# A change to a kernel

A Trainium2 kernel in raw Bass. Each change is traced through the code before it is run; then its result is given, and at the end why.

## The inputs

From the reference program:

~~~python
D_MODEL = 1024
BATCH = 1
SEQ = 512
DEPTH = 2
BLOCK = 128
EPS = 1e-6
HEAD_DIM = 64
SB_HEADS = 8
SW_HEADS = 8
SW_KV_HEADS = 2
SW_GROUP = SW_HEADS // SW_KV_HEADS
WINDOW = 128
SB_WIDTH = SB_HEADS * HEAD_DIM
SW_Q_WIDTH = SW_HEADS * HEAD_DIM
SW_KV_WIDTH = SW_KV_HEADS * HEAD_DIM
EVEN_SPLITS = [SB_WIDTH, SB_WIDTH, SB_WIDTH, SW_Q_WIDTH, SW_KV_WIDTH, SW_KV_WIDTH]
EVEN_IN_WIDTH = sum(EVEN_SPLITS)
EVEN_OUT_WIDTH = SB_WIDTH + SW_Q_WIDTH
REL_BUCKETS = 32
REL_MAX_DIST = 128
MLA_HEADS = 16
MLA_NOPE_DIM = 64
MLA_ROPE_DIM = 32
MLA_V_DIM = 64
MLA_Q_RANK = 384
MLA_KV_RANK = 256
MLA_DOWN_WIDTH = MLA_Q_RANK + MLA_KV_RANK + MLA_ROPE_DIM
ROPE_THETA = 10000.0
FFN_HIDDEN = -(-8 * D_MODEL // (3 * 256)) * 256
N_EVEN = (DEPTH + 1) // 2
N_ODD = DEPTH // 2
F32 = jnp.float32
DEPTH_2 = 1
MIX_DIM = D_MODEL
RWKV_HEADS = 8
RWKV_HEAD_DIM = 64
RWKV_DIM = RWKV_HEADS * RWKV_HEAD_DIM
LORA_W = 64
LORA_A = 64
LORA_G = 128
DIFF_HEADS = 4
DIFF_HEAD_DIM = 64
Q_BLOCK = 128
def setup_inputs(seed=0):
    out = dict(first_inputs(seed))
    for name, value in second_inputs(seed + 1).items():
        if name != "x":
            out[name + "_2"] = value
    return out
def setup_inputs(seed=0):
    import zlib
    import numpy as np
    out = dict(_drawn_inputs(seed))
    spreads = {}
    factors = {'even_sinks': 2.958,
     'mla_q_norm': 8.0,
     'mla_kv_norm': 7.014,
     'k_k_2': 8.0,
     'ln_x_b_2': 5.959,
     'lambda_q1_2': 4.301,
     'lambda_k1_2': 4.157,
     'lambda_q2_2': 5.789,
     'conv_b_2': 3.486}
    for name, (base, spread) in spreads.items():
        noise = np.random.default_rng([zlib.crc32(name.encode()), seed]).standard_normal(out[name].shape)
        drawn = base * np.exp(spread * noise) if base else spread * noise
        out[name] = __import__('jax').numpy.asarray(drawn.astype(out[name].dtype))
    for name, factor in factors.items():
        out[name] = (out[name] * factor).astype(out[name].dtype)
    return out
~~~

## The kernel

This version passes the check below. Parts that the changes do not touch are left out, as marked.

~~~python
from contextlib import ExitStack
import math
import numpy as np
import concourse.bass as bass
from concourse import mybir
F32 = mybir.dt.float32
F32R = mybir.dt.float32r
BF16 = mybir.dt.bfloat16
I32 = mybir.dt.int32
ACT = mybir.ActivationFunctionType
ALU = mybir.AluOpType
AX = mybir.AxisListType
P = 128
SEQ = 512
# ... lines 15 to 24 left out
CH = 64
NCH = SEQ // CH
# ... lines 27 to 29 left out
CONST_COLS = {}
def constants():
# ... lines 32 to 34 left out
    def put(name, a):
        full = np.zeros((P, a.shape[1]), np.float32)
        full[: a.shape[0]] = a
        at = sum(c.shape[1] for c in cols)
# ... lines 39 to 137 left out
def build(nc, d, out, scratch, stages):
# ... lines 139 to 142 left out
    for n, (name, tiles) in enumerate(NORMS):
# ... lines 144 to 155 left out
    with ExitStack() as ctx:
# ... lines 157 to 160 left out
        banks = ctx.enter_context(nc.psum_tensor("banks", [P, 8 * 512], F32))
        bank = [banks[:, 512 * i:512 * (i + 1)] for i in range(8)]
# ... lines 163 to 178 left out
        ARENA = 101 * 256
        with nc.sbuf_tensor("under_arena", [P, ARENA], F32R) as under_arena:
            pass
        arena = sb("arena", [P, ARENA])
        def C(name):
            at, n = CONST_COLS[name]
            return con[:, at:at + n]
        ident = C("ident")
        taken = [0]
        def region(n, *shape):
            a = arena[:, taken[0]:taken[0] + n]
            taken[0] += n
            assert taken[0] <= ARENA, taken[0] * 4
            if len(shape) == 2:
                return a.rearrange("p (a b) -> p a b", b=shape[1])
            if len(shape) == 3:
                return a.rearrange("p (a b c) -> p a b c", b=shape[1], c=shape[2])
            if len(shape) == 4:
                return a.rearrange("p (a b c e) -> p a b c e", b=shape[1], c=shape[2], e=shape[3])
            return a
# ... lines 199 to 325 left out
        rw_vbd = sem("rw_vbd")
        rw_bq = sem("rw_bq")
        rw_al = sem("rw_al")
        rw_a2 = sem("rw_a2")
        pe_link = sem("pe_link")
        rw_am = sem("rw_am")
        rw_turn = sem("rw_turn")
        rw_tok = sem("rw_tok")
# ... lines 334 to 337 left out
        rw_p = sem("rw_p")
        rw_pc = sem("rw_pc")
        rw_u = sem("rw_u")
        rw_uc = sem("rw_uc")
        rw_s = sem("rw_s")
        rw_st = sem("rw_st")
        rw_y = sem("rw_y")
# ... lines 345 to 353 left out
        NS = region(1024, 2, 512)
# ... lines 355 to 365 left out
        Pm = arena[:, base0:base0 + 4 * 512].rearrange("p (a b) -> p a b", b=512)
        base1 = taken[0]
# ... lines 368 to 383 left out
        Pw = arena[:, base0:base0 + 4 * 516].rearrange("p (a k s) -> p a k s", a=4, k=2)
        Sw = arena[:, sb_at:sb_at + 2 * 516].rearrange("p (a k s) -> p a k s", a=2, k=2)
        PTw = arena[:, sb_at + 3072:sb_at + 3072 + 4 * 512].rearrange("p (a b) -> p a b", b=512)
        QL_AT = [sb_at + 1280 + 512 * t for t in range(3)] + [1280]
        SBL_AT = [sb_at + 3072 + 1280 * i for i in range(3)] + [otok_at]
        def sb_tile(n, lower=False):
            at = (qa_at, ka_at)[n // 4] + 512 * (n % 4)
            if lower:
                at = QL_AT[n] if n < 4 else base0 + 512 * (n - 4)
            return slice(at, at + SEQ)
# ... lines 394 to 408 left out
        own_hi, own_lo = (under_arena[:, base1 + UW * i:base1 + UW * (i + 1)] for i in range(2))
        gain_row = arena[:, fin_at:fin_at + D]
        fin = arena[:, fin_at + D:fin_at + D + ST * D].rearrange("p (a n) -> p a n", n=D)
        early_hi, early_lo = (under_arena[:, at:at + 1024].rearrange("p (a b) -> p a b", b=512) for at in early_at)
        taken[0] = base1
# ... lines 414 to 418 left out
        PTm = arena[:, latent_at:latent_at + 4 * 512].rearrange("p (a b) -> p a b", b=512)
# ... lines 420 to 426 left out
        taken[0] = base1
        rr = region(4 * SEQ, 4, SEQ)
        sgw = region(4 * SEQ, 4, SEQ)
        kk = region(4 * SEQ, 4, SEQ)
        vv = region(4 * SEQ, 4, SEQ)
        aa = region(4 * SEQ, 4, SEQ)
        lora1 = region(SEQ)
        decay = region(4 * 4 * NCH, 4, 4, NCH)
        base2 = taken[0]
        qd = region(8 * SEQ, 8, SEQ)
        kd = region(8 * SEQ, 8, SEQ)
        vd = [NTMP[:, 0, :]] + [region(512) for _ in range(3)]
        taken[0] -= 3 * 512
        lamv = posb
# ... lines 441 to 446 stand in the diff
        resets = NS[:, 0, :]
        taken[0] = base0
        RT = region(5 * 512, 5, 512)
        sq_acc2, rstd1 = RT[:, 0, :], RT[:, 1, :]
        shift = RT[:, 2:5, :]
        raw_a, raw_b = (w_raw[:, (first["mix_out"] + i) % 2, :] for i in range(2))
        Ak = raw_a.rearrange("p (a b) -> p a b", b=CH)
        Asub = raw_b[:, 0:1024].rearrange("p (a b) -> p a b", b=BL)
        XTs = raw_b[:, 1024:2048].rearrange("p (a b) -> p a b", b=BL)
        Xs = Asub
        Xc = XTs
        otok_d = under_split[:, 6144:8192].rearrange("p (a b) -> p a b", b=512)
        outer = NS.rearrange("p a b -> p (a b)")
# ... lines 460 to 466 stand in the diff
        AR = region(1024, 2, 2, 4 * CH)
        S = region(512, 2, 4, CH)
        XTbd = [x.rearrange("p (a b) -> p a b", b=P) for x in (under_split[:, 4096:6144], late_xt)]
        Pn, U = (NS[:, i, 0:4 * CH].rearrange("p (a b) -> p a b", b=CH) for i in range(2))
        taken[0] = base0
        Aq = region(NCH * 4 * BL, NCH * 4, BL)
        bonus_in = region(4 * CH, 4, CH)
        VAtok = region(1024, 2, 2, 4, CH)
# ... lines 475 to 483 left out
        wneg, wsum, wrinv = (small[:, at:at + 8].rearrange("p (a k) -> p a k", k=2) for at in (90, 106, 188))
# ... lines 485 to 505 left out
        def rwkv_tile(j):
            if j >= 12:
                return (lora0, lora1)[j - 12]
            return (rr, kk, vv)[j // 4][:, j % 4, :]
        c0 = vcol["conv_w_2"]
        def V3(i, c, tap, half):
            at = c0 + 44 * tap + 22 * half + c
            return vec[:, bass.ds(i * 2 + at, 1)]
        def VB(i, c, half):
            at = vcol["conv_b_2"] + 22 * half + c
            return vec[:, bass.ds(i * 2 + at, 1)]
# ... lines 517 to 590 left out
        def units_read():
# ... lines 592 to 594 left out
            for u, (stage, _) in enumerate(units):
# ... lines 596 to 599 left out
                elif stage.endswith("_down") and ffn_name in hid_base:
# ... lines 601 to 635 left out
            return x[:, 0:2 * P * tiles].rearrange("p (k s) -> p k s", k=2)
        def chunk(n):
            return slice(n * CH, (n + 1) * CH)
        def base_of(h):
# ... lines 640 to 647 stand in the diff
            return x.rearrange("p (a b) -> p a b", a=4)
        def compact(b, at=0):
            return pairs(bank[b][:, at:at + 4 * CH])
        def two_banks(b, at=0):
            both = banks[:, 512 * b:512 * (b + 2)].rearrange("p (e x) -> p e x", e=2)
            return both[:, :, at:at + 2 * CH].rearrange("p e (a d) -> p a e d", a=2)
        def by_pair(x):
            return x.rearrange("p (a e) d -> p a e d", a=2)
        def feature_blocks(x):
            return x.rearrange("p (a b) -> p a b", b=P)
        def token_major(half, t):
# ... lines 659 to 664 stand in the diff
            return bank[6 if c else 7][:, 0:4 * BL]
        inv = nc.dram_tensor("inverse_blocks", (3, P, BL * BL), F32, kind="Internal").ap()
        VAR, GATE = (4, 5), (6, 7)
        CENTRE = (4, 5, 7, 4)
        ABANK = (7, 5, 7, 6)
        PRE = (4, 5, 7, 4, 5, 7, 4, 5)
        TURN_BANK = (0, 1, 0, 1, 6, 7, 0, 1)
        EVEN_OUT = ((0, 7), (2, 2), (1, 7), (3, 2))
# ... lines 673 to 676 left out
        SBOFF = {0: 0, 1: 512, 3: 896, 2: 1024}
# ... lines 678 to 684 left out
        def _(sp):
# ... lines 686 to 734 left out
            while u < NU:
# ... lines 736 to 745 left out
                elif stage.startswith("ffn"):
# ... lines 747 to 756 left out
                else:
# ... lines 758 to 760 left out
                    if u == first["mix_out"] + 1:
                        sp.wait_ge(rw_t, NCH)
# ... lines 763 to 775 left out
        def _(pool):
# ... lines 777 to 807 left out
            for s in stages:
# ... lines 809 to 815 left out
                if s == "ffn2":
                    sum_squares("post")
                    at = vcol["ln_ffn_post_2"]
                    gains = d["vec_rows"][at:at + KT, :].rearrange("a p -> (a p)").unsqueeze(0)
# ... lines 820 to 830 left out
                if s == "mix2":
# ... lines 832 to 841 left out
                    for t in range(4):
# ... lines 843 to 845 left out
                        link(pool.tensor_tensor(kk[:, t, :], kk[:, t, :], RT[:, 3, :], ALU.mult))
                        pool.tensor_tensor(kk[:, t, :], kk[:, t, :], RT[:, 2, :], ALU.mult).then_inc(rw_rk, 1)
# ... lines 848 to 875 left out
                    def bonus(c):
                        if c >= 1:
                            pool.wait_ge(rw_a2, 2 * c)
                        r_k = V("r_k_2", 0, 4).unsqueeze(2).broadcast_to([P, 4, CH])
                        link(pool.tensor_tensor(bonus_in, KRr[:, :, chunk(c)], kk[:, :, chunk(c)], ALU.mult))
                        pool.tensor_tensor(bonus_in, bonus_in, r_k, ALU.mult).then_inc(rw_bq, 1)
# ... lines 882 to 889 stand in the diff
                            m = pool.tensor_copy(Aq[quarter(2 * h), 4 * first:4 * last, :],
                                                 Ak[quarter(2 * h), 4 * first:4 * last, quarter(1)])
                            if h == 0:
# ... lines 893 to 899 left out
                    inner_rows(1, NCH)
                    pool.wait_ge(rw_al, 2)
                    for c in range(1, NCH):
# ... lines 903 to 905 left out
        def _(act):
# ... lines 907 to 913 left out
            def split(u):
# ... lines 915 to 919 left out
                for to, frm in split_pieces(u, w_raw, w_hi):
                    last = act.activation(to, frm, ACT.Copy)
# ... lines 922 to 930 left out
            def high(name, p):
                k = tile_at(name, p)
                act.wait_ge(*x_ready(name, p))
                act.activation(XH[:, k, :], X[:, k, :], ACT.Copy, scale=gain_of(name, k)).then_inc(norm_hi, 1)
# ... lines 935 to 942 left out
            def up_split():
# ... lines 944 to 946 left out
                act.activation(w_hi[:, u % 2, :], w_raw[:, u % 2, :], ACT.Copy).then_inc(w_hi_ready, 1)
            def turned_kept(k):
                act.wait_ge(turned, 10 + k + 1)
                act.activation(X[:, k, :], bank[TURN_BANK[k]][:, :], ACT.Copy).then_inc(turned_out, 1)
            def own_split(u):
                act.wait_ge(w_loaded[u % 2], 16 * (u // 2 + 1))
                act.wait_ge(gn_out, 4)
                act.wait_ge(rw_yc, NCH)
                act.activation(own_hi, w_raw[:, u % 2, :], ACT.Copy).then_inc(w_hi_ready, 1)
# ... lines 956 to 959 left out
            def attention(name, between=lambda n: None):
                A = ATT[name]
                groups, g0, h0 = A["list"], A["g0"], A["h0"]
                def evacuate(n):
# ... lines 964 to 969 left out
                    act.activation(PTb[:, g % 2, lo:hi], bank[3 + g % 2][:, lo:hi], ACT.Copy).then_inc(at_pt, 1)
# ... lines 971 to 988 left out
            def latent_attention(half):
                A = ATT[f"mla{half}"]
                groups, g0 = A["list"], A["g0"]
                def evacuate(n):
# ... lines 993 to 998 left out
                    act.activation(PTm[:, g % 4, lo:hi], bank[3 + g % 2][:, lo:hi], ACT.Copy).then_inc(at_pt, 1)
                def pair_high(p):
                    act.wait_ge(at_o, g0 + 6 * p + 6)
                    pp = 4 * half + p
                    act.activation(latent_pair(pp)[0], bank[5 + pp % 2][:, :], ACT.Copy).then_inc(ot_hi, 1)
# ... lines 1004 to 1021 left out
            def banded_attention():
                def evacuate(n):
# ... lines 1024 to 1027 left out
                    act.activation(PTw[:, n % 4, 0:2 * P * tiles], bank[n % 2][:, 0:2 * P * tiles],
                                   ACT.Copy).then_inc(wn_pt, 1)
# ... lines 1030 to 1048 left out
            def even_out_high(m):
                t, at = EVEN_OUT[m]
                act.wait_ge(wn_o, 8 if m < 2 else 16)
                act.activation(XH[:, 4 + t, :], bank[at][:, :], ACT.Copy).then_inc(ot_hi, 1)
# ... lines 1053 to 1062 left out
            def query_key_high(n):
                act.wait_ge(lin_free, lin_base["even"] + n + 1)
                act.activation(under_arena[:, sb_tile(n)], arena[:, sb_tile(n, True)], ACT.Copy).then_inc(sb_round, 1)
# ... lines 1066 to 1087 left out
            def out_pair(t):
# ... lines 1089 to 1091 left out
                act.activation(sb_out(t)[0], bank[SBOUT][:, :], ACT.Copy).then_inc(sb_ohi, 1)
# ... lines 1093 to 1107 left out
            def even():
                high("even", 0)
                act.wait_ge(w_first, 16)
                act.activation(w_hi[:, 0, 0:1024], w_raw[:, 0, 0:1024], ACT.Copy).then_inc(w_hi_ready, 1)
# ... lines 1112 to 1114 left out
                act.activation(w_hi[:, 0, 1024:2048], w_raw[:, 0, 1024:2048], ACT.Copy).then_inc(w_hi_ready, 1)
# ... lines 1116 to 1136 left out
            def ffn_hidden_split(s, u0, j):
                for c in range(2):
                    k = 2 * j + c
                    to = XH[:, k % 4, :] if j else early_hi[:, c, :]
                    act.activation(to, hid[:, k, :], ACT.Copy).then_inc(hs_hi, 1)
            def ffn(s):
# ... lines 1143 to 1145 left out
                def up_high(i, last=False):
# ... lines 1147 to 1151 left out
                    act.activation(w_hi[:, (u0 + 1) % 2, :], w_raw[:, (u0 + 1) % 2, :], ACT.Copy).then_inc(w_hi_ready, 1)
                def body(i):
# ... lines 1154 to 1165 left out
                    else:
                        act.wait_ge(w_loaded[u0 % 2], i * 16 + 16 * (u0 // 2 + 2))
                        act.wait_ge(g_ready, i * 2 + (h0 + 2))
                        act.activation(w_hi[:, u0 % 2, :], w_raw[:, u0 % 2, :], ACT.Copy).then_inc(w_hi_ready, 1)
# ... lines 1170 to 1198 left out
                with act.Fori(0, 4) as i:
                    for c in range(2):
# ... lines 1201 to 1203 left out
                        act.activation(w_hi[:, slot, :], w_raw[:, slot, :], ACT.Copy).then_inc(w_hi_ready, 1)
                        for e in range(2):
                            act.activation(XH[:, 2 * c + e:2 * c + e + 1, :],
                                           hid[:, bass.ds(i * 4 + (4 + 2 * c + e), 1), :], ACT.Copy).then_inc(hs_hi, 1)
# ... lines 1208 to 1227 left out
            def mla():
# ... lines 1229 to 1241 left out
                for k in range(3):
                    act.wait_ge(xh_free, xh_freed["mla"] + k + 1)
                    act.activation(XH[:, k, :], cq[:, k, :], ACT.Copy, scale=gain_of("q", k)).then_inc(norm_hi, 1)
                reciprocal_root("q", to=rstd1)
                L += 6
                for half in range(2):
                    for u in tok_units(f"mla_q{half}"):
                        split(u + 1)
                        for t in range(4):
                            h = 4 * (u - first[f"mla_q{half}"]) + t
                            act.wait_ge(lin_ready, L + h + 1)
                            act.activation(qc[0:64, h, :], bank[(L + h) % 4][0:64, :], ACT.Copy).then_inc(lin_act, 1)
# ... lines 1254 to 1256 left out
                        if half == 0 and u == first["mla_q0"]:
                            for i in range(2):
                                act.wait_ge(kv_normed, i + 1)
                                act.wait_ge(xh_free, xh_freed["mla"] + 3 + i + 1)
                                act.activation(XH[:, 3 + i, :], cq[:, 3 + i, :], ACT.Copy).then_inc(norm_hi, 1)
                    L += 8
                    for u in tok_units(f"mla_kv{half}"):
                        split(u + 1)
                        for t in range(4):
                            act.wait_ge(lin_ready, L + t + 1)
                            act.activation(kc[0:64, 2 * t, :], bank[(L + t) % 4][0:64, :], ACT.Copy).then_inc(lin_act, 1)
                    if half == 0:
                        act.wait_ge(krope_ready, 1)
                        act.activation(kc[64:128, :, :], krope[64:128, :].unsqueeze(1).broadcast_to([64, 8, SEQ]),
                                       ACT.Copy).then_inc(krope_spread, 1)
# ... lines 1272 to 1274 left out
            def mix2():
# ... lines 1276 to 1300 left out
                for t in range(4):
# ... lines 1302 to 1305 left out
                    act.activation(aa[:, t, :], bank[PRE[2 * t + 1]][:, :], ACT.Sigmoid,
                                   bias=V("w_iclr0_2", t)).then_inc(rw_sig, 1)
                exp_and_log()
                for t in range(4):
                    if t >= 1:
                        act.wait_ge(rw_keys, t)
                    act.activation(RT[:, 1, :], kk[:, t, :], ACT.Square, scale=V("k_k_2", t)).then_inc(rw_sqs, 1)
                    if t >= 1:
                        act.wait_ge(rw_rk, t)
                    act.activation(RT[:, 3, :], aa[:, t, :], ACT.Identity, scale=V("k_a_2", t),
# ... lines 1316 to 1328 left out
                act.activation(fac[:, :, 0:NCH - 1], facl[:, :, 0:NCH - 1], ACT.Exp, scale=-DS)
                act.wait_ge(rw_rk, 4)
                attention("diff")
                def off_diagonal(c):
                    act.wait_ge(rw_t, c + 1)
                    if c >= 1:
                        act.wait_ge(rw_xx, c)
                    for h in range(2):
                        r = quarter(2 * h + 1)
                        m = act.activation(Toff[r, :, :], pairs(off_block(c)[r, :]), ACT.Copy, scale=-1.0)
                    m.then_inc(rw_tl, 1)
                def values_by_token(c):
                    act.wait_ge(rw_turn, 2 * c + 1)
                    if c >= 2:
                        act.wait_ge(rw_y, c - 1)
                    act.activation(VAtok[:, c % 2, :, :, :].rearrange("p a t d -> p (a t d)"), bank[6][:, :],
# ... lines 1345 to 1357 stand in the diff
                off_diagonal(0)
                for c in range(NCH):
                    act.wait_ge(rw_p, 2 * c + 1)
                    if c >= 1:
                        act.wait_ge(rw_u, c)
                    act.activation(by_pair(Pn), two_banks(0), ACT.Copy, scale=-1.0).then_inc(rw_pc, 1)
# ... lines 1364 to 1381 stand in the diff
                        act.wait_ge(gn_var, t - 1)
                    act.activation(NS[:, t % 2, :], vv[:, t, :], ACT.Square).then_inc(gn_sq, 1)
                def group_rstd(t):
                    act.wait_ge(gn_var, t + 1)
# ... lines 1386 to 1390 left out
                def group_high(t):
                    act.wait_ge(gn_out, t + 1)
                    act.activation(XH[:, t, :], Xi[:, t % 2, :], ACT.Copy).then_inc(gn_hi, 1)
                act.wait_ge(rw_yc, NCH)
# ... lines 1395 to 1416 left out
        def _(dve):
# ... lines 1418 to 1523 left out
            def even_out_low(m):
                t, at = EVEN_OUT[m]
# ... lines 1526 to 1534 left out
            def two_parts(h, piece):
# ... lines 1536 to 1538 left out
                at, to = sp_high[h % 2] + lo, SBL_AT[h % 4] + lo
                link(dve.tensor_copy(under_arena[:, at:at + n], SBL[h % 4][:, lo:lo + n]))
                dve.tensor_tensor(under_arena[:, to:to + n], SBL[h % 4][:, lo:lo + n],
                                  under_arena[:, at:at + n].bitcast(F32), ALU.subtract).then_inc(sb_sp, 1)
# ... lines 1543 to 1571 left out
            def even():
# ... lines 1573 to 1587 left out
                for u in tok_units("even_qkv"):
# ... lines 1589 to 1624 left out
                    if j == 0:
# ... lines 1626 to 1633 left out
                        at = vcol["final_norm"]
                        dve.tensor_scalar(gain1c, vec[:, at:at + KT], 1.0 / 32, None, ALU.mult)
                        at2 = vcol["ln_attn_pre_2"]
                        dve.tensor_tensor(gain12, vec[:, at:at + KT], vec[:, at2:at2 + KT], ALU.mult).then_inc(gains_ready, 1)
# ... lines 1638 to 1966 left out
            def mix2():
# ... lines 1968 to 2011 left out
                def value(j):
                    at = 256 * (j // 4)
# ... lines 2014 to 2103 left out
            def rwkv_chunks():
                incl, strict = (C(n).unsqueeze(1).broadcast_to([P, 4, CH]) for n in ("incl", "strict"))
                def by_keys(c):
                    dve.wait_ge(rw_a2, 2 * c + 1)
                    by_key = pairs(bank[4][:, :])
                    dve.tensor_tensor(KV[:, c % 2, :, :], by_key[:, :, CH:2 * CH], strict, ALU.mult)
                    dve.tensor_tensor(pairs(AR[:, c % 2, 1, :]), by_key[:, :, 0:CH], incl, ALU.mult).then_inc(rw_am, 1)
                def by_rates(c):
                    dve.wait_ge(rw_a2, 2 * c + 2)
                    dve.tensor_tensor(pairs(AR[:, c % 2, 0, :]), compact(5), incl, ALU.mult)
                    y = vv[:, :, chunk(c)]
                    dve.wait_ge(rw_vbd, c + 1)
                    dve.tensor_tensor(y, y, compact(5, 4 * CH), ALU.mult).then_inc(rw_am, 1)
# ... lines 2117 to 2127 left out
                def added(c):
                    dve.wait_ge(rw_y, c + 1)
# ... lines 2130 to 2143 left out
                for c in range(NCH):
                    if c >= 1:
                        added(c - 1)
                    if c + 1 < NCH:
# ... lines 2148 to 2150 left out
                        dve.wait_ge(rw_s, c + 1)
                        if c == 0:
                            dve.tensor_tensor(by_pair(new), two_banks(2), by_pair(rate), ALU.mult).then_inc(rw_st, 1)
# ... lines 2154 to 2160 left out
            def group_norm():
# ... lines 2162 to 2174 left out
                dve.wait_ge(rw_yc, NCH)
# ... lines 2176 to 2187 left out
            dve.tensor_copy(identR[:, :], ident).then_inc(setup_ready, 1)
# ... lines 2189 to 2194 left out
        def _(pe):
# ... lines 2196 to 2456 left out
            def z(t):
# ... lines 2458 to 2460 left out
                for piece, keys in enumerate(((1, 3, 2), (0,))):
                    if t >= 1:
                        pe.wait_ge(sb_w, 4 * t - 1 + piece)
                    for j in keys:
                        bk, c = SBANK[j]
                        for i, (k, q) in enumerate(((kh, qh), (kh, ql), (kl, qh))):
                            for e in range(2):
                                pe.matmul(bank[SBSET[e][bk]][:, c:c + SEQ - P * j], k[side(e), P * j:P * (j + 1)],
                                          q[side(e), P * j:SEQ], start=(j != 3 and i == 0), stop=True,
                                          skip_group_check=True)
# ... lines 2471 to 2476 left out
            def suffix(h):
                for piece, keys in enumerate(((3, 2, 1), (0,))):
                    pe.wait_ge(sb_sp, 2 * h + piece + 1)
                    for j in keys:
                        bk, c = SBANK[j]
                        o = bank[SBSET[h % 2][bk]]
                        for e in range(3, j - 1, -1):
                            n, at = SEQ - P * e, SBOFF[e]
# ... lines 2485 to 2568 left out
                        def part(k, t, i):
                            w, x = ((hi, XH), (hi, XL), (lo, XH))[i]
                            return pe.matmul(bank[t][:, :], w[:, k, P * t:P * (t + 1)], x[:, k, :],
                                             start=(k == 0 and i == 0), stop=(k == KT - 1 and i == 2))
# ... lines 2573 to 2877 left out
            def value_mean(t):
# ... lines 2879 to 2882 left out
                pe.matmul(bank[CENTRE[t]][:, :], C("half_ones"), vv[:, t, :], start=True, stop=True).then_inc(rw_vm, 1)
# ... lines 2884 to 2898 left out
                pe.matmul(bank[7][:, :], C("half_ones"), RT[:, 1, :], start=True, stop=True).then_inc(rw_sum, 1)
            def inner(i):
                if i == 1:
# ... lines 2902 to 2910 stand in the diff
            def fill(n, b=1):
                for _ in range(n):
                    pe.matmul(bank[b][:, :], ident, con[:, 0:512], start=True, stop=True)
# ... lines 2914 to 2986 stand in the diff
                    pe.wait_ge(rw_al, min(c, 1) + 1)
                    if c == 0:
                        pe.wait_ge(inv_back, 128)
                    else:
                        pe.wait_ge(rw_xt, c)
                    for t in range(4):
                        for h in range(2):
                            m = pe.matmul(off_block(c)[quarter(2 * h + 1), part(t, BL)], Aq[quarter(2 * h), 4 * c + t, :],
                                          Xc[quarter(2 * h), 4 * c + t, :], start=True, stop=True)
                    m.then_inc(rw_t, 1)
                def inverse(c):
# ... lines 2998 to 3000 left out
                    for t in range(4):
                        for h in range(2):
                            r = quarter(2 * h + 1)
                            m = pe.matmul(inverse_block(c)[quarter(2 * h), part(t, BL)], Toff[r, t, :], XT(c)[r, t, r],
                                          start=True, stop=True)
                    m.then_inc(rw_xx, 1)
                def diff_out(t):
                    pe.wait_ge(ot_ready, t + 1)
                    for i in range(ST):
                        m = pe.transpose(bank[t][:, P * i:P * (i + 1)], otok_d[:, i, P * t:P * (t + 1)], ident)
                    m.then_inc(ot_turned, 1)
                def diff_kept(t):
# ... lines 3013 to 3147 stand in the diff
                u = first["mix_out"]
                hi, lo = wv(u, 256, KT)
                def gate(t):
                    if t >= 2:
# ... lines 3152 to 3169 left out
                pe.wait_ge(rw_yc, NCH)
# ... lines 3171 to 3189 left out
            for j in range(3):
                m = pe.transpose(bank[0][:, P * j:P * (j + 1)], vrow[:, j, :], ident)
# ... lines 3192 to 3218 left out
~~~

## The check

Each version is built for the chip and then run in the instruction-level simulator with its race detector on. The run must end, and the outputs must be finite and agree with the reference within bounds. A version can fail by a data race, a semaphore race, a deadlock, NaN or inf, wrong values, a read of memory that it has not written, or a refusal by the build. The simulator fills memory that was never written with NaN and refuses most reads of bytes that still belong to an earlier tile. The race detector takes semaphore waits and drains, with what follows from them, as order. Queue order serves between TensorE's matmuls and transposes, except in the row-tile case below; on another engine it does not order a compute instruction's write after an earlier compute instruction's read, whatever the distance. It also counts as data races, when nothing orders them, two engines on one PSUM bank and 32-partition quadrant, reads included; two matmuls from different row tiles of one tiling mode into one bank and quadrant; and two Pool instructions in which different Q7 cores both read or both write the same 16 partitions, the cores being counted from each operand's start partition. A wait on an engine's compute instruction covers its earlier compute instructions. Most reads of SBUF or PSUM bytes last written under another tensor's name are refused, padding included.

## Change 1, to the kernel above

~~~diff
--- before.py
+++ after.py
@@ -441,6 +441,7 @@
         odt = rstd.rearrange("p (a b) -> p a b", b=P)
         KRr, KRk = rr, sgw
         KRrk = arena[:, base1:base1 + 8 * SEQ].rearrange("p (a t s) -> p a t s", a=2, t=4)
+        KVA = arena[:, base1 + 8 * SEQ:base1 + 20 * SEQ].rearrange("p (a t s) -> p a t s", a=3, t=4)
         lora0 = NS[:, 1, :]
         cmid, cend, fac, facl = (decay[:, i, :, :] for i in range(4))
         wup = NTMP
@@ -460,7 +461,7 @@
         taken[0] = base2
         KV = region(512, 2, 4, CH)
         KKtok = region(512, 2, 4, CH)
-        Vc = region(4 * CH, 4, CH)
+        Tc = region(3 * 4 * CH, 3, 4 * CH)
         Toff = region(4 * BL, 4, BL)
         taken[0] = base2 + 4096
         late_xt = region(2048)
@@ -640,8 +641,10 @@
             return 64 * (h % 2)
         def side(h):
             return slice(CH * h, CH * (h + 1))
-        def token_side(t, r):
-            return side((r + t) % 2)
+        def token_side(t):
+            return side(t % 2)
+        def token_slot(t, r):
+            return 2 * (t // 2) + r
         def quarter(q):
             return slice(BL * q, BL * (q + 1))
         def pairs(x):
@@ -659,6 +662,8 @@
             return X[:, 4 * half:4 * half + 4, P * t:P * (t + 1)]
         def XT(c):
             return XTbd[c // 4][:, 4 * (c % 4):4 * (c % 4) + 4, :]
+        def turned_keys(c):
+            return pairs(bank[0][:, 4 * CH:8 * CH] if c else bank[3][:, 0:4 * CH])
         def off_block(c):
             return bank[0][:, 4 * BL:8 * BL] if c else bank[7][:, 0:4 * BL]
         def inverse_block(c):
@@ -882,8 +887,8 @@
                         pool.wait_ge(rw_bq, c + 1)
                     def value_rows(c):
                         if c >= 1:
-                            pool.wait_ge(rw_turn, 2 * c - 1)
-                        pool.tensor_copy(Vc, vv[:, :, chunk(c)]).then_inc(rw_vbd, 1)
+                            pool.wait_ge(rw_turn, 2 * c)
+                        pool.tensor_copy(Tc.rearrange("p a (t s) -> p a t s", t=4), KVA[:, :, :, chunk(c)]).then_inc(rw_vbd, 1)
                         pool.wait_ge(rw_vbd, c + 1)
                     def inner_rows(first, last):
                         for h in range(2):
@@ -1345,13 +1350,14 @@
                                    ACT.Copy).then_inc(rw_tok, 1)
                 def keys_by_token(c):
                     act.wait_ge(rw_turn, 2 * c + 2)
-                    act.activation(by_pair(KKtok[:, c % 2, :, :]), two_banks(2, 2 * CH), ACT.Copy).then_inc(rw_tok, 1)
+                    act.activation(KKtok[:, c % 2, :, :], turned_keys(c), ACT.Copy).then_inc(rw_tok, 1)
                 def diff_out(t):
                     act.wait_ge(ot_turned, turn_base["mix2"] + t + 1)
                     act.activation(XH[:, 4 + t, :], bank[t][:, :], ACT.Copy, scale=subg).then_inc(ot_hi, 1)
                 act.wait_ge(sub_sum, 1)
                 link(act.activation(ssd, ssd, ACT.Ln, scale=1.0 / 128, bias=epsb[:, 1:2]))
                 act.activation(ssd, ssd, ACT.Exp, scale=-0.5).then_inc(sub_rstd, 1)
+                keys_by_token(0)
                 values_by_token(0)
                 diff_out(0)
                 diff_out(1)
@@ -1364,18 +1370,15 @@
                     if c == 0:
                         diff_out(2)
                         diff_out(3)
-                    elif c + 1 < NCH:
-                        keys_by_token(c)
                     act.wait_ge(rw_u, c + 1)
                     if c >= 1:
                         act.wait_ge(rw_y, c)
                     act.activation(U, compact(1, 4 * CH), ACT.Copy).then_inc(rw_uc, 1)
-                    if c == 0:
-                        keys_by_token(0)
                     if c == NCH - 1:
                         split(first["mix_out"])
                     if c + 1 < NCH:
                         off_diagonal(c + 1)
+                        keys_by_token(c + 1)
                         values_by_token(c + 1)
                 def group_square(t):
                     if t >= 2:
@@ -2902,9 +2905,9 @@
                     pe.wait_ge(rw_ak, 1)
                 pe.wait_ge(rw_keys, 2 * i + 2)
                 for c in range(NCH):
-                    for t in (2 * i, 2 * i + 1):
-                        for r in range(2):
-                            m = pe.matmul(bank[ABANK[t]][token_side(t, r), chunk(c)], aa[side(r), t, chunk(c)],
+                    for r in range(2):
+                        for t in (2 * i, 2 * i + 1):
+                            m = pe.matmul(bank[ABANK[token_slot(t, r)]][token_side(t), chunk(c)], aa[side(r), t, chunk(c)],
                                           KRk[side(r), t, chunk(c)], start=True, stop=True)
                         if c == NCH - 1:
                             m.then_inc(rw_a, 1)
@@ -2914,73 +2917,73 @@
             def rwkv_chunks():
                 def part(t, n=CH):
                     return slice(n * t, n * (t + 1))
-                def key_rate(c, t):
-                    for r in range(2):
-                        m = pe.matmul(bank[5][token_side(t, r), part(t)], aa[side(r), t, chunk(c)], KRr[side(r), t, chunk(c)],
-                                      start=True, stop=True)
+                def key_rate(c, r):
+                    for t in range(4):
+                        m = pe.matmul(bank[5][token_side(t), part(token_slot(t, r))], aa[side(r), t, chunk(c)],
+                                      KRr[side(r), t, chunk(c)], start=True, stop=True)
                     return m
-                def key_key(c, t):
-                    for r in range(2):
-                        m = pe.matmul(bank[4][token_side(t, r), part(t, P)].rearrange("p (a b) -> p a b", a=2),
-                                      kk[side(r), t, chunk(c)], KRrk[side(r), :, t, chunk(c)], start=True, stop=True)
-                    return m
+                def key_key(c, t, r):
+                    return pe.matmul(bank[4][token_side(t), part(token_slot(t, r), P)].rearrange("p (a b) -> p a b", a=2),
+                                     kk[side(r), t, chunk(c)], KRrk[side(r), :, t, chunk(c)], start=True, stop=True)
                 def bonus():
                     return pe.matmul(bank[5][:, 4 * CH:8 * CH], C("half_ones"), bonus_in, start=True, stop=True)
-                def turn_value(t):
+                def turn_values():
+                    for i in range(2):
+                        pe.transpose(bank[6][:, part(i, P)], Tc[:, 1, part(i, P)], ident)
+                    for i in range(2):
+                        m = pe.transpose(bank[6][:, part(2 + i, P)], Tc[:, 2, part(i, P)], ident)
+                    m.then_inc(rw_turn, 1)
+                def turn_keys(c):
+                    at = 4 * CH if c else 0
+                    for i in range(2):
+                        m = pe.transpose(bank[0 if c else 3][:, at + P * i:at + P * (i + 1)],
+                                         Tc[:, 0, part(i, P)], ident)
+                    m.then_inc(rw_turn, 1)
+                def from_values(c):
                     for r in range(2):
-                        pe.matmul(bank[6][token_side(t, r), part(t)], Vc[side(r), t, :], ident[side(r), side(r)],
-                                  start=True, stop=True)
-                def turn_rate(c, t):
-                    for r in range(2):
-                        m = pe.matmul(bank[6][token_side(t, r), part(4 + t)], aa[side(r), t, chunk(c)],
-                                      ident[side(r), side(r)], start=True, stop=True)
+                        for t in range(4):
+                            k, n = token_side(t), token_slot(t, r)
+                            m = pe.matmul(bank[r][k, part(t // 2)], KV[k, c % 2, n, :], VAtok[k, c % 2, 0, n, :],
+                                          start=(t < 2), stop=(c == 0), skip_group_check=True)
                     return m
-                def turn_key(c, t):
-                    for r in range(2):
-                        m = pe.matmul(bank[2 + t % 2][token_side(t, r), part(2 + t // 2)], kk[side(r), t, chunk(c)],
-                                      ident[side(r), side(r)], start=True, stop=True)
+                def from_state(c):
+                    for i in range(2):
+                        for t in (2 * i, 2 * i + 1):
+                            for r in range(2):
+                                m = pe.matmul(bank[r][token_side(t), part(i)], KRk[side(r), t, chunk(c)],
+                                              S[side(r), c % 2, t, :], start=False, stop=True, skip_group_check=True)
                     return m
-                def from_values(c, t):
-                    for r in range(2):
-                        k = token_side(t, r)
-                        m = pe.matmul(bank[t % 2][k, part(t // 2)], KV[k, c % 2, t, :], VAtok[k, c % 2, 0, t, :],
-                                      start=(t < 2), stop=(c == 0), skip_group_check=True)
-                    return m
-                def from_state(c, t):
-                    for r in range(2):
-                        m = pe.matmul(bank[t % 2][token_side(t, r), part(t // 2)], KRk[side(r), t, chunk(c)], S[side(r), c % 2, t, :],
-                                      start=False, stop=True, skip_group_check=True)
-                    return m
-                def state_solved(c, t, last=False):
-                    for r in range(2):
-                        k = token_side(t, r)
-                        m = pe.matmul(bank[1][k, part(4 + t)], XT(c)[k, t, k], Pn[k, t, :], start=True, stop=True)
-                    if last:
-                        m.then_inc(rw_u, 1)
-                def state_values(c, t):
-                    for r in range(2):
-                        k = token_side(t, r)
-                        pe.matmul(bank[2 + t % 2][side(r), part(t // 2)], KKtok[k, c % 2, t, :], VAtok[k, c % 2, 0, t, :],
-                                  start=(t < 2), stop=False, skip_group_check=True)
-                def state_update(c, t):
-                    for r in range(2):
-                        k = token_side(t, r)
-                        m = pe.matmul(bank[2 + t % 2][side(r), part(t // 2)], VAtok[k, c % 2, 1, t, :], U[k, t, :],
-                                      start=False, stop=True, skip_group_check=True)
+                def state_solved(c):
+                    for n in range(4):
+                        m = pe.matmul(bank[1][:, part(4 + n)], XT(c)[:, n, :], Pn[:, n, :], start=True, stop=True)
+                    m.then_inc(rw_u, 1)
+                def state_values(c):
+                    for i in range(2):
+                        for t in (2 * i, 2 * i + 1):
+                            for r in range(2):
+                                k, n = token_side(t), token_slot(t, r)
+                                pe.matmul(bank[2 + t % 2][side(r), part(i)], KKtok[k, c % 2, n, :], VAtok[k, c % 2, 0, n, :],
+                                          start=(i == 0), stop=False, skip_group_check=True)
+                def state_update(c):
+                    for i in range(2):
+                        for t in (2 * i, 2 * i + 1):
+                            for r in range(2):
+                                k, n = token_side(t), token_slot(t, r)
+                                m = pe.matmul(bank[2 + t % 2][side(r), part(i)], VAtok[k, c % 2, 1, n, :], U[k, n, :],
+                                              start=False, stop=True, skip_group_check=True)
                     return m
                 def out_values(c, t):
                     for r in range(2):
-                        k = token_side(t, r)
-                        pe.matmul(bank[7][side(r), part(t)], VAtok[k, c % 2, 0, t, :], AR[k, c % 2, 1, part(t)],
+                        k, n = token_side(t), token_slot(t, r)
+                        pe.matmul(bank[7][side(r), part(t)], VAtok[k, c % 2, 0, n, :], AR[k, c % 2, 1, part(n)],
                                   start=(t == 0), stop=False, skip_group_check=True)
-                def out_state(c, t):
-                    for r in range(2):
-                        pe.matmul(bank[7][side(r), part(t)], S[side(r), c % 2, t, :], KRr[side(r), t, chunk(c)],
-                                  start=False, stop=False, skip_group_check=True)
+                def out_state(c, t, r):
+                    pe.matmul(bank[7][side(r), part(t)], S[side(r), c % 2, t, :], KRr[side(r), t, chunk(c)],
+                              start=False, stop=False, skip_group_check=True)
                 def out_update(c, t):
                     for r in range(2):
-                        k = token_side(t, r)
-                        m = pe.matmul(bank[7][side(r), part(t)], U[k, t, :], AR[k, c % 2, 0, part(t)],
+                        k, n = token_side(t), token_slot(t, r)
+                        m = pe.matmul(bank[7][side(r), part(t)], U[k, n, :], AR[k, c % 2, 0, part(n)],
                                       start=False, stop=True, skip_group_check=True)
                     return m
                 def off_diagonal(c):
@@ -3013,135 +3016,108 @@
                     pe.wait_ge(ot_lo, ot_base["mix2"] + t + 1)
                 pe.wait_ge(rw_rk, 4)
                 pe.wait_ge(rw_keys, 4)
-                key_key(0, 0)
-                key_key(0, 2)
-                key_rate(0, 0)
-                key_rate(0, 2).then_inc(pe_link, 1)
+                for t in range(4):
+                    key_key(0, t, 0)
+                key_rate(0, 0).then_inc(pe_link, 1)
                 pe.wait_ge(rw_bq, 1)
                 bonus()
                 pe.wait_ge(pe_link, 1)
-                key_key(0, 1)
-                key_key(0, 3).then_inc(rw_a2, 1)
-                key_rate(0, 1)
-                key_rate(0, 3).then_inc(rw_a2, 1)
+                for t in range(4):
+                    m = key_key(0, t, 1)
+                m.then_inc(rw_a2, 1)
+                key_rate(0, 1).then_inc(rw_a2, 1)
                 pe.wait_ge(rw_vbd, 1)
                 pe.wait_ge(at_on, ATT["diff"]["h0"] + 8)
-                for t in (0, 2):
-                    turn_value(t)
-                    m = turn_rate(0, t)
-                m.then_inc(pe_link, 1)
-                fill(1)
-                pe.wait_ge(pe_link, 2)
-                for t in (1, 3):
-                    turn_value(t)
-                    m = turn_rate(0, t)
-                m.then_inc(rw_turn, 1)
-                fill(1)
+                turn_values()
+                turn_keys(0)
+                fill(2)
                 for t in range(4):
+                    if t == 3:
+                        pe.wait_ge(rw_tok, 1)
                     diff_out(t)
                 pe.wait_ge(rw_am, 1)
-                key_key(1, 0)
-                key_key(1, 2)
+                for t in range(4):
+                    key_key(1, t, 1)
                 off_diagonal(0)
-                pe.wait_ge(rw_tok, 1)
+                pe.wait_ge(rw_tok, 2)
                 diff_kept(1)
-                for t in range(4):
-                    m = from_values(0, t)
-                m.then_inc(rw_p, 1)
+                from_values(0).then_inc(rw_p, 1)
                 inverse(0)
                 for c in range(NCH):
                     last = c == NCH - 1
                     if c >= 1:
                         pe.wait_ge(rw_st, c)
                         pe.wait_ge(rw_p, 2 * c)
-                        for t in range(4):
-                            m = from_state(c, t)
-                        m.then_inc(rw_p, 1)
+                        from_state(c).then_inc(rw_p, 1)
+                    for t in range(4):
                         if not last:
-                            for t in range(4):
-                                m = turn_key(c, t)
-                            m.then_inc(rw_turn, 1)
+                            m = key_key(c + 1, t, 0)
+                            if t == 3:
+                                m.then_inc(rw_a2, 1)
+                        if c >= 1:
+                            if t % 2:
+                                m = out_update(c - 1, t)
+                                if t == 3:
+                                    m.then_inc(rw_y, 1)
+                            else:
+                                out_values(c - 1, t + 1)
+                                if c >= 2:
+                                    out_state(c - 1, t, 1)
+                                    out_state(c - 1, t + 1, 1)
                     pe.wait_ge(rw_xt, c + 1)
                     if not last:
                         pe.wait_ge(rw_vbd, c + 2)
-                        pe.wait_ge(rw_tok, 2 * c + 1)
-                    for te in (0, 2):
-                        if not last:
-                            turn_value(te)
-                        if c >= 1:
-                            out_values(c - 1, te + 1)
-                        if not last:
-                            turn_rate(c + 1, te)
-                        if c >= 1:
-                            m = out_update(c - 1, te + 1)
-                    if c >= 1:
-                        m.then_inc(rw_y, 1)
+                        pe.wait_ge(rw_tok, 2 * c + 2)
+                        turn_values()
                     if c == 0:
                         fill(1, 7)
                     pe.wait_ge(rw_pc, c + 1)
-                    for te in (0, 2):
-                        state_solved(c, te)
-                        if not last:
-                            m = key_key(c + 1, te + 1)
-                        state_solved(c, te + 1, te == 2)
+                    state_solved(c)
                     if not last:
-                        m.then_inc(rw_a2, 1)
+                        turn_keys(c + 1)
+                        off_diagonal(c + 1)
                     if c == 0:
                         diff_kept(3)
-                        for t in range(4):
-                            m = turn_key(0, t)
-                        m.then_inc(rw_turn, 1)
                     if not last:
-                        off_diagonal(c + 1)
-                        pe.wait_ge(rw_tok, 2 * c + 2)
-                        for t in range(4):
-                            state_values(c, t)
+                        state_values(c)
                     if c >= 1:
                         pe.wait_ge(rw_yc, c)
-                    if not last:
-                        pe.wait_ge(rw_a2, 2 * c + 3)
-                    for te in (0, 2):
-                        out_values(c, te)
-                        if not last:
-                            turn_value(te + 1)
-                            m = turn_rate(c + 1, te + 1)
-                        if c >= 1:
-                            out_state(c, te)
-                            out_state(c, te + 1)
-                    if not last:
-                        m.then_inc(rw_turn, 1)
+                    out_values(c, 0)
+                    out_values(c, 2)
                     pe.wait_ge(rw_uc, c + 1)
                     if not last:
-                        for t in range(4):
-                            m = state_update(c, t)
-                        m.then_inc(rw_s, 1)
+                        state_update(c).then_inc(rw_s, 1)
                     pe.wait_ge(rw_am, 2 * c + 2)
-                    for te in (0, 2):
-                        m = out_update(c, te)
-                        if not last:
-                            key_rate(c + 1, te + 1)
+                    if not last:
+                        key_rate(c + 1, 1)
                     if c + 2 < NCH:
                         pe.wait_ge(rw_am, 2 * c + 3)
-                        key_key(c + 2, 0)
-                        key_key(c + 2, 2)
-                    if not last:
+                    for t in range(4):
+                        if c + 2 < NCH:
+                            key_key(c + 2, t, 1)
+                        if c >= 1:
+                            out_state(c, t, 0)
+                        if t % 2 == 0:
+                            m = out_update(c, t)
+                    if last:
+                        m.then_inc(pe_link, 1)
+                    else:
                         pe.wait_ge(rw_am, 2 * c + 3)
-                        pe.wait_ge(rw_tok, 2 * c + 3)
+                        pe.wait_ge(rw_tok, 2 * c + 4)
                         inverse(c + 1)
-                        for t in range(4):
-                            m = from_values(c + 1, t)
-                        m.then_inc(rw_p, 1)
+                        from_values(c + 1).then_inc(rw_p, 1)
                         pe.wait_ge(rw_xx, c + 2)
                         key_rate(c + 1, 0)
-                        key_rate(c + 1, 2)
                         pe.wait_ge(rw_bq, c + 2)
                         bonus().then_inc(rw_a2, 1)
-                m.then_inc(pe_link, 1)
                 def last_values():
-                    pe.wait_ge(pe_link, 3)
+                    pe.wait_ge(pe_link, 2)
+                    c = NCH - 1
+                    for t in range(4):
+                        out_state(c, t, 1)
                     for t in (1, 3):
-                        out_values(NCH - 1, t)
-                        m = out_update(NCH - 1, t)
+                        out_values(c, t)
+                        m = out_update(c, t)
                     m.then_inc(rw_y, 1)
                 return last_values
             def group_norm(L, last_values):
~~~

### Trace

1. Hunks in order.
- 441: `KVA`, a view of `kk`, `vv`, `aa` (arena `base1+8*SEQ` to `base1+20*SEQ`).
- 460: `Vc` (256 columns) becomes `Tc` (768); `Toff` moves up 512.
- 640: `token_side(t)` = `side(t%2)`; `token_slot(t,r)` = `2*(t//2)+r`.
- 659: `turned_keys(c)`: bank 3 columns 0:256 for c=0, else bank 0 columns 256:512.
- 882: Pool copies `KVA` into `Tc` after `rw_turn >= 2c`.
- 1345, 1364: `keys_by_token` reads `turned_keys` and runs before `values_by_token`.
- 2902: `inner` swaps its loops; bank `ABANK[token_slot]`; `rw_a` increment sits in the r loop.
- 2914: helpers rewritten; transposes into banks 6, 0, 3; `state_solved` is 128 rows.
- 3013: PE schedule; `pe_link` and `rw_tok` counts change, `rw_turn` and `rw_y` increments move.

2. Space. The regions end at 512+512+768+4·BL. `Xc` holds 32 blocks in 1024 columns, so BL=32 and the end is `base2+1920`, below `base2+4096`. `qd` starts at `base2` with tiles of 512: `Tc` (1024:1792) and `Toff` (1792:1920) now lie in `qd[:,2]` and `qd[:,3]`, against 1024:1408 (`qd[:,2]` only) before. The Pool wait ahead of `value_rows(0)` is left out.

3. Counts. `rw_turn`: `turn_values` gives 2c+1, `turn_keys(c)` 2c+2 (c=0: 1, 2; c=7: 15, 16), matching ACT's waits. Pool's `2c` covers both readers of `Tc`. `rw_tok`: keys 2c+1, values 2c+2; PE's waits 1, 2, `2c+2`, `2c+4` fit. `pe_link`: one in the prologue, one at `last`, wait 2. `rw_a`: two increments per `inner`, as before. `rw_a2`: 1, 2, then 2c+3 and 2c+4. All agree.

4. Row tiles in `inner` and the prologue. r=0 (rows 0:64) writes `ABANK[0]`=7 and r=1 writes `ABANK[1]`=5; for i=1, banks 7 and 6. Separate banks. `key_key(0,t,0)` and `key_rate(0,0)` use rows 0:64 on both sides of banks 4 and 5; `pe_link` 1 precedes the r=1 set. `key_key(1,t,1)` follows `rw_am >= 1`, hence `rw_a2` 1. Closed.

5. Banks 0/1, `from_values` then `from_state`. `from_values` writes `bank[r][k]` from row tile k=`side(t%2)`; `from_state` writes the same place from row tile `side(r)`, a different tile for (t=1, r=0). `pe.wait_ge(rw_p, 2*c)` is the increment of `from_values(c)`: ordered. Next `from_values(c+1)` follows `rw_pc`. `start=(t<2)` flags the first write of each side in each bank, so accumulation is sound; `turn_keys(c+1)` clears bank 0 bits only after `rw_pc` and before the next `from_values` start.

6. Bank 7, `out_*`. Row tiles: `out_values`/`out_update` with even t use rows 0:64 on both sides, odd t rows 64:128; `out_state(.,r)` uses rows `side(r)` on side r. Late in trip c all are rows 0:64. In trip c+1 the rows-64:128 set follows `rw_st >= c+1` and `rw_p >= 2c+2`; the latter comes from `from_values(c+1)`, issued after the even set, and a wait covers earlier PE instructions. `out_values(c+1,0)` waits `rw_yc`. The tail waits `pe_link` 2. Chunk 0 skips `out_state` in both halves; chunk 1 gets r=0 in trip 1, r=1 in trip 2. Ordered throughout.

7. Bank 4. `key_key(c+2,t,1)` at the end of trip c follows `rw_am >= 2c+3`, the DVE read of chunk c+1. `key_key(c+2,t,0)` in trip c+1 follows `rw_p >= 2c+2`, issued after the r=1 set. For trip 0, `key_key(1,t,0)` has no `rw_p` wait. Between it and `key_key(1,t,1)` stand `rw_al`, `inv_back`, `rw_tok >= 2`, `diff_kept(1)` and the left-out head of `inverse` (lines 2998 to 3000). `rw_tok` 2 derives from `rw_turn` 2, `diff_kept(1)` from `diff_out(1)`: both earlier than the keys. `inverse` reads `Toff`, which ACT writes after `rw_t`, incremented by `off_diagonal(0)` after `key_key(1,t,1)`. That dependence must be in the left-out wait, and it covers the keys.

8. Bank 5. `key_rate(c+1,1)` follows `rw_am >= 2c+2`, which comes from `rw_a2` 2c+2, covering `key_rate(c,0)`. `key_rate(c+1,0)` follows `rw_xx >= c+2`, a later PE increment. No overlap.

9. Bank 0, PE against ACT. Trip c order: `turn_keys(c+1)` writes 256:512, `off_diagonal(c+1)` writes 128:256 and increments `rw_t`. ACT reads `off_block` after `rw_t`, then `turned_keys`: no PE write remains in flight. The next bank 0 write, `from_values(c+1)`, follows `rw_tok >= 2c+4`. `turn_keys(c+1)` follows `rw_pc`. DVE's `two_banks(2)` does not touch bank 0. For c=0: `turn_keys(0)` into bank 3 follows `at_on`; `diff_out(3)` waits `rw_tok >= 1`. Closed on printed lines.

10. `KKtok[(c+1)%2]` rewritten by `keys_by_token(c+1)`: reader `state_values(c-1)` precedes `state_solved(c)`, whose `rw_u >= c+1` ACT has waited. `VAtok` reader `out_values(c-1, odd)` is covered by `rw_y >= c`. Fine.

11. Banks 2/3. `state_values` writes `bank[2+t%2]` from row tile `side(t%2)` only: one tile per bank. `start=(i==0)` covers both sides. The DVE read (`rw_st >= c`) precedes. At c=0, `diff_kept(3)` comes first. Bank 6 `turn_values` follows `rw_tok >= 2c+2`, but `inverse_block(c)` is also bank 6 for c≥1; its reader is covered by `rw_xt >= c+1`, and `inverse(c+1)` follows `rw_tok >= 2c+4`. Ordered.

12. Layouts. Transposing `Tc[:,a,128i:128(i+1)]` puts tile t=2i+e tokens on partitions `side(e)` and features r in columns: slot 2i+r. It matches. `two_banks(0)` gives Pn slot 2a+e with bank e=r: matches. `ABANK[token_slot]` keeps the consumers' slot order. `state_solved` with 128 rows needs the off-diagonal 64-blocks of `XT` to be written zeros; earlier reads took `[k,t,k]` only. The name `XTbd` and 128 columns per slot fit a block-diagonal store, but the zeroing is not in the printed lines and no hunk adds it.

13. Pool now reads `kk` and `aa`. `kk` is Pool's own product, with `rw_rk` increments; `aa` is last written by DVE, with `rw_keys` increments. Pool's own wait on `rw_rk` is left out; `bonus` reads `kk` already. The removed `rw_a2 >= 2c+3` guarded bank-4-independent row tiles of `state_solved` and the keys; step 7 covers bank 4, and bank 1's `state_solved` is now 128-row mode. `from_values(c+1)` into bank 1 follows `rw_uc`.

14. Cycles. Trip 0: PE `turn_values` needs `rw_vbd` 2 (Pool needs `rw_turn` 2, given). ACT `values_by_token(c+1)` needs `rw_y >= c`, issued early in trip c. ACT `off_diagonal(c+1)` needs `rw_t`, issued before PE waits `rw_uc`. `by_keys(c+1)` needs `rw_a2` 2c+3, issued early. No cycle appears.

15. Weighing. No printed line yields a fault. The riskiest printed access is the bank 7 switch from rows 0:64 to rows 64:128, closed by `pe.wait_ge(rw_p, 2 * c)`. Open points rest on left-out lines: the zeros of `XT`, `Tc`/`Toff` reaching into `qd[:,3]`, and the head of `inverse`. The forecast is a pass.

Verdict before the run: it passes the check (chance of passing: 62 in 100).

### Result

The version failed with a data race.

~~~text
PsumBankConflict: PSUM bank conflict (core 0): PE WRITE(banks) and the earlier PE WRITE(banks) both use PSUM bank 7, partitions 0-31, and nothing orders them: the earlier instruction is PE instruction #7223 and engine PE is only synchronized with PE instructions through #7222. PSUM collision: two Tensor Engine matmuls from different row tiles (stationary operands at SBUF partitions 0 and 64, tiling mode 64x64) write the same PSUM bank quadrant (partitions 0-63 and 0-63) without ordering. The PE array runs different row tiles of one tiling mode concurrently; on trn2 this is NRT error 1004 (PSUM_COLLISION) at 4 or more fp32 columns per matmul and silently wrong sums at 1-2 columns.
Prior Instruction I-11417 :  PE Matmult out=[dt.float32@banks_set+3776:[[4096, 64], [1, 64]]] in=[dt.float32@arena_set+7104:[[25856, 64], [1, 64]], dt.float32@arena_set+23616:[[25856, 64], [1, 64]]] start_tensor_calc=False stop_tensor_calc=False tile_size=(64, 64) tile_position=(0, 0) 
Current Instruction I-11424 :  PE Matmult out=[dt.float32@banks_set+3648:[[4096, 64], [1, 64]]] in=[dt.float32@arena_set+1677696:[[25856, 64], [1, 64]], dt.float32@arena_set+1659136:[[25856, 64], [1, 64]]] start_tensor_calc=False stop_tensor_calc=False tile_size=(64, 64) tile_position=(64, 0) 
~~~

## Trying a fix

Prior: bank 7 starts at 3584, so 3776 is part(3), side 0, tile (0,0): `out_state(c, 3, 0)`. Current: 3648 is part(1), side 0, tile (64,0): `out_values(c, 1)` in `last_values`. The arena offsets 23616 (S) and 7104 (KRr) give c=7. In the last trip t=2 sets `m` to the r=1 matmul of `out_update(7, 2)`; t=3 then issues `out_state(7, 3, 0)` without touching `m`. So the change's `m.then_inc(pe_link, 1)` marks #7222, and `pe_link` 2 leaves #7223 open; step 6 took that wait as cover. The increment can sit on the last row-tile-0 write. Returning the matmul from `out_state` and assigning it does so without moving work. Earlier trips are covered by `from_values(c + 1)` and its `rw_p`; `rw_y` marks the final `out_update`.

~~~diff
--- before.py
+++ after.py
@@ -2979,5 +2979,5 @@
                                   start=(t == 0), stop=False, skip_group_check=True)
                 def out_state(c, t, r):
-                    pe.matmul(bank[7][side(r), part(t)], S[side(r), c % 2, t, :], KRr[side(r), t, chunk(c)],
+                    return pe.matmul(bank[7][side(r), part(t)], S[side(r), c % 2, t, :], KRr[side(r), t, chunk(c)],
                               start=False, stop=False, skip_group_check=True)
                 def out_update(c, t):
@@ -3097,5 +3097,5 @@
                             key_key(c + 2, t, 1)
                         if c >= 1:
-                            out_state(c, t, 0)
+                            m = out_state(c, t, 0)
                         if t % 2 == 0:
                             m = out_update(c, t)
~~~

With t=3 the last trip leaves `m` on `out_state(7, 3, 0)`, so `pe_link` 2 covers #7223 and every earlier row-tile-0 write before `last_values` starts. The count stays at two, no instruction moves, and the other uses of `m` reassign it first. The run had already reached the tail of chunk 7, so little is left to race; wrong values could still show, for instance if the off-diagonal blocks of `XT` are not zero. A pass is expected. Chance of passing: 85 in 100.

The patched version passed the check.

The run confirms the cause and the cure: the matmuls are the same in the same order, and `pe_link` now rides on `out_state(7, 3, 0)`. The leading `out_state(c, t, 1)` calls of `last_values` write side 1 and did not race with #7223; the rest of the change is kept. It was not run on a chip. Both hunks are needed together, since the assignment needs the returned matmul. The run shows no wrong values, so the forecast's doubt about the zeros of `XT` did not materialise.

## Why change 1 failed

The deciding rule is that of the Trainium skill, "PSUM — Partial Sum Buffer": matmuls from different row tiles of one tiling mode that write one bank and quadrant need synchronisation, even on disjoint columns. Before the change, `out_update(7, 2)` was the last bank 7 write of the last trip and carried the increment. On a chip, an overlap at 64 columns raises error 1004 by that page; whether these two overlap in time is not run.

The trace in hindsight. Step 6 closed the tail with "The tail waits `pe_link` 2" and "Ordered throughout"; step 3 had only counted "one at `last`". Step 3's count is right; step 6 took the increment to ride on the last matmul of the trip, and did not go through the last trip call by call. In trips 1 to 6, `from_values(c + 1).then_inc(rw_p, 1)` follows the loop and covers the `out_state` at t=3; the `if last:` branch has no such instruction. Step 15 named the right kind of access, the switch from rows 0:64 to rows 64:128 in bank 7, but only its `rw_p` closure, so its "No printed line yields a fault" was false: the deciding lines are all printed.

Step 13's account of the removed `rw_a2 >= 2c+3` wait is wrong: that wait stood between the even and the odd `turn_value` and `turn_rate` calls, which wrote the same quadrants of bank 6 from different row tiles. The change replaces those calls with transposes over all 128 rows. The runs showed no second fault. The open points of step 15 stand unchanged in the patched version, which passed.

To carry over. When an increment is attached to a variable assigned under a condition inside a loop, run the last trip by hand and name the instruction that carries it. A wait on that increment does not order any matmul issued after that one against a later write from another row tile into the same bank and quadrant.
